# A change to a kernel

A Trainium2 kernel in raw Bass. Each change is traced through the code before it is run; then its result is given, and at the end why.

## The inputs

From the reference program:

~~~python
D_MODEL = 2048
BATCH = 1
SEQ = 256
DEPTH = 1
DN_HEADS = 8
DN_DK = 128
DN_DV = 128
CONV_W = 4
RET_HEADS = 8
RET_DK = 64
RET_DV = 128
CHUNK = 64
ROPE_BASE = 10000.0
N_KEYS = 128
N_EXPERTS = N_KEYS * N_KEYS
PK_HEADS = 8
PK_DQ = 256
PK_TOPK = 16
TOK_BLOCK = 128
PLE_DIM = 256
EPS = 1e-6
DN_QK = DN_HEADS * DN_DK
DN_V = DN_HEADS * DN_DV
CONV_CH = 2 * DN_QK + DN_V
RET_QK = RET_HEADS * RET_DK
RET_V = RET_HEADS * RET_DV
D_MIX = DN_V + RET_V
SPLIT_SIZES = (CONV_CH, DN_V, DN_HEADS, DN_HEADS, RET_QK, RET_QK, RET_V, RET_V)
IN_COLS = CONV_CH + DN_V + 2 * DN_HEADS + 2 * RET_QK + 2 * RET_V
kernel_name = "hybrid_deltanet_retention_peer_block"
_drawn_inputs = setup_inputs
def setup_inputs(seed: int = 0) -> dict:
    key = jax.random.key(seed)
    ks = jax.random.split(key, 24)
    f32 = jnp.float32
    def nrm(k, shape, scale):
        return jax.random.normal(k, shape, f32) * scale
    def gain(k, shape):
        return 1.0 + 0.02 * jax.random.normal(k, shape, f32)
    L = DEPTH
    x = nrm(ks[0], (BATCH, SEQ, D_MODEL), 1.0)
    p = nrm(ks[1], (L, BATCH, SEQ, PLE_DIM), 1.0)
    positions = (jax.random.randint(ks[2], (BATCH, 1), 0, 1024, dtype=jnp.int32)
                 + jnp.arange(SEQ, dtype=jnp.int32)[None, :])
    norm_mix = gain(ks[3], (L, D_MODEL))
    w_in = nrm(ks[4], (L, D_MODEL, IN_COLS), D_MODEL ** -0.5)
    conv_w = nrm(ks[5], (L, CONV_CH, CONV_W), CONV_W ** -0.5)
    a_log = jnp.log(jax.random.uniform(ks[6], (L, DN_HEADS), f32, 1.0, 16.0))
    dt = jnp.exp(jax.random.uniform(ks[7], (L, DN_HEADS), f32, math.log(1e-3), math.log(1e-1)))
    dt_bias = dt + jnp.log(-jnp.expm1(-dt))
    dn_norm = gain(ks[8], (L, DN_DV))
    ret_gn_w = gain(ks[9], (L, RET_V))
    ret_gn_b = nrm(ks[10], (L, RET_V), 0.02)
    w_out = nrm(ks[11], (L, D_MIX, D_MODEL), D_MIX ** -0.5)
    norm_ffn = gain(ks[12], (L, D_MODEL))
    w_pq = nrm(ks[13], (L, D_MODEL, PK_HEADS * PK_DQ), D_MODEL ** -0.5)
    sub_keys = nrm(ks[14], (L, PK_HEADS, 2, N_KEYS, PK_DQ // 2), (PK_DQ // 2) ** -0.5)
    expert_u = nrm(ks[15], (L, N_EXPERTS, D_MODEL), D_MODEL ** -0.5)
    expert_v = nrm(ks[16], (L, N_EXPERTS, D_MODEL), PK_HEADS ** -0.5)
    norm_ple = gain(ks[17], (L, D_MODEL))
    w_ple_gate = nrm(ks[18], (L, D_MODEL, D_MODEL), D_MODEL ** -0.5)
    w_ple_proj = nrm(ks[19], (L, PLE_DIM, D_MODEL), PLE_DIM ** -0.5)
    norm_final = gain(ks[20], (D_MODEL,))
    return {"x": x, "p": p, "positions": positions, "norm_mix": norm_mix, "w_in": w_in,
            "conv_w": conv_w, "a_log": a_log, "dt_bias": dt_bias, "dn_norm": dn_norm,
            "ret_gn_w": ret_gn_w, "ret_gn_b": ret_gn_b, "w_out": w_out, "norm_ffn": norm_ffn,
            "w_pq": w_pq, "sub_keys": sub_keys, "expert_u": expert_u, "expert_v": expert_v,
            "norm_ple": norm_ple, "w_ple_gate": w_ple_gate, "w_ple_proj": w_ple_proj,
            "norm_final": norm_final}
def setup_inputs(seed=0):
    import zlib
    import numpy as np
    out = dict(_drawn_inputs(seed))
    spreads = {}
    factors = {'dn_norm': 11.183,
     'ret_gn_w': 11.174,
     'ret_gn_b': 11.436,
     'norm_ffn': 7.489,
     'norm_ple': 64.0,
     'norm_final': 8.27}
    for name, (base, spread) in spreads.items():
        noise = np.random.default_rng([zlib.crc32(name.encode()), seed]).standard_normal(out[name].shape)
        drawn = base * np.exp(spread * noise) if base else spread * noise
        out[name] = __import__('jax').numpy.asarray(drawn.astype(out[name].dtype))
    for name, factor in factors.items():
        out[name] = (out[name] * factor).astype(out[name].dtype)
    return out
~~~

## The kernel

This version passes the check below. Parts that the changes do not touch are left out, as marked.

~~~python
from contextlib import ExitStack
import numpy as np
import concourse.bass as bass
from concourse import mybir
F32 = mybir.dt.float32
F32R = mybir.dt.float32r
BF16 = mybir.dt.bfloat16
I32 = mybir.dt.int32
U32 = mybir.dt.uint32
ALU = mybir.AluOpType
ACT = mybir.ActivationFunctionType
AX_X = mybir.AxisListType.X
ds = bass.ds
P = 128
SEQ = 256
TB = SEQ // P
D = 2048
DC = D // P
# ... lines 19 to 23 left out
N_KEYS = 128
# ... lines 25 to 33 left out
WEIGHINGS = TB * PK_HEADS // WEIGH_UNITS
GATE_TILES = 4
WEIGH_TILES = WEIGH_UNITS * UNIT_TILES + GATE_TILES
WEIGH_ROUNDS = WEIGH_TILES // 4
LAST_WEIGH = WEIGH_TILES * (WEIGHINGS - 1) + GATE_TILES
# ... lines 39 to 50 left out
TILE = 1024
RAW = 4
SPLIT = 2
CONV_CHUNKS = CONV_CH // P
RQK_CHUNKS = 2 * RET_HEADS * RET_DK // P
IN_CHUNKS = CONV_CHUNKS + RQK_CHUNKS
ROW_GROUPS = 6
T_ROW = 2 * IN_CHUNKS
FEW = 32
MANY = SEQ - FEW
# ... lines 61 to 67 stand in the diff
T_OUT = T_ROW + 8 * ROW_GROUPS
T_PQ = T_OUT + 8 * D // 512
PQ_CHUNKS = PK_HEADS * 2
T_U = T_PQ + 2 * PQ_CHUNKS
CHUNKS = N_KEYS
T_V = T_U + 2 * CHUNKS
T_PLE = T_V + 2 * CHUNKS
# ... lines 75 to 93 left out
    half = np.arange(HALF, dtype=np.float32)
# ... lines 95 to 111 left out
def build(nc, x, w_in_cols, w_in_rows, w_ab, w_out, w_pq, expert_u, expert_v, u_table, v_table, w_gate, w_ple, p_t,
          positions, norm_ffn, keep_c, mix_c, norm_cols, conv_cols, sub_keys_t, ab_cols, dn_norm, ret_gn_w,
          ret_gn_b, norm_final, out, h_spill, gate_map, few_picks, few_scales):
    with ExitStack() as ctx:
        def sb(name, shape, dt=F32):
            return ctx.enter_context(nc.sbuf_tensor(name, shape, dt))
        def sem(name):
            return ctx.enter_context(nc.semaphore(name))
        arena = sb("arena", [P, CHUNKS * SEQ])
        raw = sb("raw", [P, RAW, TILE])
        hi = sb("hi", [P, SPLIT, TILE], F32R)
        lo = sb("lo", [P, SPLIT, TILE], F32R)
        act_pair = sb("act_pair", [P, DC, 2 * SEQ], F32R)
        act_hi, act_lo = act_pair[:, :, 0:SEQ], act_pair[:, :, SEQ:2 * SEQ]
        pre = sb("pre", [P, 2, MANY])
# ... lines 127 to 139 left out
        ps = ctx.enter_context(nc.psum_tensor("ps", [P, 8, 512], F32))
        ident = keep[:, C_IDENT:C_IDENT + P]
        iota = keep[:, C_IOTA:C_IOTA + P]
        small = gate_in_sb[:].rearrange("p a b -> p (a b)")
        gb, tmp8, gate_t = small[:, 0:SEQ], small[:, SEQ:2 * SEQ], small[:, 2 * SEQ:3 * SEQ]
        ones_m = small[:, 896:1024]
        diag = small[:, 1024:1024 + TB * P].rearrange("p (b n) -> p b n", b=TB)
        place = small[:, 1280:1536].bitcast(U32).rearrange("p (u r) -> p u r", u=16)
# ... lines 148 to 153 stand in the diff
            v = arena[:, start:start + n]
            if len(shape) == 1:
                return v
            names = "abcd"[:len(shape)]
            return v.rearrange("p (" + " ".join(names) + ") -> p " + " ".join(names),
                               **dict(zip(names[1:], shape[1:])))
        xh = region(0, TB, D)
# ... lines 161 to 173 left out
        weights_landed = [sem(f"weights_landed{i}") for i in range(RAW)]
        hi_ready, lo_ready = sem("hi_ready"), sem("lo_ready")
        hi_used, lo_used = sem("hi_used"), sem("lo_used")
# ... lines 177 to 189 left out
        def load_tile(sp, n, slot, src, first=False):
            if not first:
                sp.wait_ge(lo_ready, n - RAW + 1)
            sp.dma_start(raw[:, slot, :], src).then_inc(weights_landed[slot], 16)
        def round_tile(act, n, slot, use, turn, first=False):
            act.wait_ge(weights_landed[slot], 16 * turn + 16)
            if not first:
                act.wait_ge(hi_used, n - SPLIT + 1)
                act.wait_ge(lo_ready, n - SPLIT + 1)
            act.activation(hi[:, use, :], raw[:, slot, :], ACT.Copy).then_inc(hi_ready, 1)
        def rest_tile(dve, n, slot, use, first=False):
            dve.wait_ge(hi_ready, n + 1)
            if not first:
# ... lines 203 to 208 stand in the diff
                    (base + k) // RAW + (per // RAW) * i)
        def pair_tile(pe, n, use, k, out_ap, turn=None, tokens=SEQ):
            def first_tokens(x):
                return x if tokens == SEQ else x.rearrange("p (h t) -> p h t", h=2)[:, :, 0:tokens]
            pe.wait_ge(hi_ready, n + 1)
            for d8 in range(8):
                d = 8 * k + d8
                if turn is not None:
                    wait_turned(pe, turn, d, 1)
                mm = pe.matmul(first_tokens(out_ap), hi[:, use, d8 * P:(d8 + 1) * P], first_tokens(act_pair[:, d, :]),
                               start=(d == 0), stop=False)
            mm.then_inc(hi_used, 1)
            pe.wait_ge(lo_ready, n + 1)
            for d8 in range(8):
                mm = pe.matmul(out_ap[:, 0:tokens], lo[:, use, d8 * P:(d8 + 1) * P], act_hi[:, 8 * k + d8, 0:tokens],
                               start=False, stop=(k == 1 and d8 == 7))
            mm.then_inc(lo_used, 1)
        def both_halves(bank):
            return ps[:, bank, :].rearrange("p (h t) -> p t h", h=2)
        def row_tile(pe, n, use, k, outs, last=7, turn=None, first_d=0):
            pe.wait_ge(hi_ready, n + 1)
            for tb in range(TB):
                for k2 in range(2):
                    if turn is not None and tb == 0:
                        wait_turned(pe, turn, 2 * k + k2, 4)
                    w, d, t = hi[:, use, k2 * 512:(k2 + 1) * 512], 2 * k + k2, slice(tb * P, tb * P + P)
                    pe.matmul(outs[tb], act_hi[:, first_d + d, t], w, start=(d == 0), stop=False)
                    mm = pe.matmul(outs[tb], act_lo[:, first_d + d, t], w, start=False, stop=False)
            mm.then_inc(hi_used, 1)
            pe.wait_ge(lo_ready, n + 1)
            for tb in range(TB):
                for k2 in range(2):
                    mm = pe.matmul(outs[tb], act_hi[:, first_d + 2 * k + k2, tb * P:tb * P + P],
                                   lo[:, use, k2 * 512:(k2 + 1) * 512], start=False,
                                   stop=(k == last and k2 == 1))
            mm.then_inc(lo_used, 1)
# ... lines 245 to 268 left out
        def gate_banks(parity):
            return ps[:, 6 - 2 * parity:8 - 2 * parity, :]
        def half_range(half):
            return range(DC) if half is None else range(8 * half, 8 * half + 8)
        def turned_rows(d, half):
            bank = d // 2 if half is None else 4 + d // 2 if half == 0 else d // 2 - 4
            return ps[:, bank, (d % 2) * SEQ:(d % 2 + 1) * SEQ]
        def pe_turn_half(pe, rows_ap, half):
            for b in range(4):
                for k in range(4):
                    d, tb = 8 * half + 2 * b + k // 2, k % 2
                    mm = pe.transpose(ps[:, 4 - 4 * half + b, k * P:(k + 1) * P], rows_ap[:, tb, d * P:(d + 1) * P], ident)
                mm.then_inc(turned, 1)
        def pe_turn(pe, rows_ap):
            for b in range(8):
                for k in range(4):
                    d, tb = 2 * b + k // 2, k % 2
                    mm = pe.transpose(ps[:, b, k * P:(k + 1) * P], rows_ap[:, tb, d * P:(d + 1) * P], ident)
# ... lines 287 to 289 left out
        def act_turn(act, turn, w, half=None, between={}):
            for d in half_range(half):
                if d in between:
                    between[d]()
                act.wait_ge(turned, 8 * turn + d // 2 + 1)
                src = turned_rows(d, half)
                act.activation(act_hi[:, d, :], src, ACT.Copy,
                               scale=turn_scale(w, d)).then_inc(act_hi_ready, 1)
        def dve_turn(dve, turn, w, half=None, between={}):
            for d in half_range(half):
                if d in between:
                    between[d]()
                dve.wait_ge(act_hi_ready, DC * turn + 2 * (d // 2) + 2)
                src = turned_rows(d, half)
                dve.scalar_tensor_tensor(act_lo[:, d, :], src, turn_scale(w, d),
                                         act_hi[:, d, :].bitcast(F32), ALU.mult, ALU.subtract).then_inc(act_lo_ready, 1)
        def wait_turned(pe, turn, d, banks):
            pe.wait_ge(act_lo_ready, DC * turn + (max(d + 1, 8) if turn == 3 else max(d + 1, 2 * banks)))
# ... lines 308 to 381 left out
        experts = region(0, CHUNKS, MANY)
        few_part = keep[:, C_IOTA:C_IOTA + 2 * FEW_STEPS]
        x_few, few_rows = region(CHUNKS * MANY, D), region(CHUNKS * SEQ - D, D)
        few_sum = x_few
        few_slots = [few_rows[:, 0:TILE], few_rows[:, TILE:D], region(4608, TILE), region(4608 + TILE, TILE)]
        v_cols = [small[:, 0:8 * MANY].rearrange("p (b t) -> p b t", b=8), region(CHUNKS * MANY - 2048, 8, MANY)]
# ... lines 388 to 413 left out
        few_done, few_pre, few_gelu = sem("few_done"), sem("few_pre"), sem("few_gelu")
# ... lines 415 to 450 left out
        def take_ple(dve, g):
            dve.wait_ge(lo_used, T_PLE + g + 1)
            dve.tensor_copy(ple[:, :, 512 * g:512 * (g + 1)],
                            ps[:, 2 - 2 * (g % 2):4 - 2 * (g % 2), :]).then_inc(taken, 1)
# ... lines 455 to 460 left out
        def _(sp):
# ... lines 462 to 476 left out
            sp.dma_start(gate_map.rearrange("(p a f) o -> p a (f o)", p=P, f=SPREAD),
                         zeros.unsqueeze(1).broadcast_to([P, CHUNKS * MANY // SPREAD, SPREAD])).then_inc(map_cleared, 16)
# ... lines 479 to 512 left out
        def _(act):
# ... lines 514 to 550 left out
            act.activation(ab_part(0), ab_w[:, 0:8], ACT.Copy).then_inc(ab_hi_ready, 1)
# ... lines 552 to 554 left out
            act.activation(ab_part(0), ab_w[:, 8:16], ACT.Copy).then_inc(ab_hi_ready, 1)
# ... lines 556 to 574 left out
            with act.Fori(0, 8) as p:
                for k in range(4):
# ... lines 577 to 580 left out
                    if k == 2:
                        act.wait_ge(qk_summed, p + 1)
                        act.activation(roots, ps[:, 5, :], ACT.Sqrt, bias=eps_c).then_inc(qk_root, 1)
# ... lines 584 to 597 left out
            def k_to_rows(b):
                for g in range(2):
                    act.wait_ge(kv_turned, 4 * b + 2 * g + 1)
                    act.activation(k_row[:, 2 * b + g], psg[:, 2 * g], ACT.Copy).then_inc(k_rows, 1)
            k_to_rows(0)
            for tb in range(TB):
                act.wait_ge(ret_out, tb + 1)
                act.activation(mixed[:, tb, 1024:2048], ps2[:, 2 + tb], ACT.Copy).then_inc(ret_copied, 1)
# ... lines 606 to 610 left out
            def copy_inner(level):
                for g in range(4):
                    act.wait_ge(inner_done, 4 * level + g - 3)
                    act.activation(inner[:, g], psg[:, g], ACT.Copy).then_inc(inner_copied, 1)
# ... lines 615 to 622 left out
            for k in range(2):
                round_tile(act, *tile_at(T_OUT, 0, 4, k))
            copy_inner(LEVELS - 1)
            act.wait_ge(blocks_ready, 4 * LEVELS)
            for j in range(8):
                e = act.activation(k_dec[:, j // 4, j % 4], k_row[:, j // 4, j % 4], ACT.Copy, scale=end_dec[:, j:j + 1])
# ... lines 629 to 631 left out
            act.activation(v_new[:, 1], psg[:, 1], ACT.Copy).then_inc(values_copied, 1)
            for g in range(2):
                act.wait_ge(state_done, g + 1)
                act.activation(state[:, g], psg[:, 4 + g], ACT.Copy).then_inc(state_copied, 1)
# ... lines 636 to 638 left out
            def copy_values(g):
                act.wait_ge(new_done, g + 3)
                act.activation(v_new[:, 2 + g], psg[:, 4 + g], ACT.Copy).then_inc(values_copied, 1)
            def scale_state(g):
                act.wait_ge(q_state, g + 1)
                for j in range(4):
                    h = 4 * g + j
                    e = act.activation(q_out[:, g, j], psg[:, 2 + g, j], ACT.Copy, scale=exp_g[:, 1, h:h + 1])
# ... lines 647 to 666 left out
            for j in range(4):
                e = act.activation(o_rows(3)[:, j], o_rows(3)[:, j], ACT.Copy, scale=o_stat[:, 1, 12 + j:13 + j])
# ... lines 669 to 671 left out
            def group_rounds(base, after, start=2):
                for n in range(4 * 8):
                    if n >= start:
                        round_tile(act, *tile_at(base + n // 4 * 4, 0, 4, n % 4))
# ... lines 676 to 683 left out
            for k in range(2):
                round_tile(act, *tile_at(T_PQ, 0, 4, k))
# ... lines 686 to 698 left out
            for k in range(2, 4):
                round_tile(act, *tile_at(T_PQ, 0, 4, k))
            def copy_scores(q):
                for tb in range(TB):
                    act.wait_ge(scores_done, TB * q + tb + 1)
                    act.activation(scores_quad[:, q, :, tb], ps[:, score_bank(q, tb), :].rearrange("p (j n) -> p j n", j=2),
                                   ACT.Copy).then_inc(scores_ready, 1)
            for i in range(1, PQ_CHUNKS // 2):
                for k in range(4):
                    round_tile(act, *tile_at(T_PQ, i, 4, k))
# ... lines 709 to 715 left out
            def expert_round(i, first=False):
                for c in range(2):
                    for k in range(2):
                        round_tile(act, *tile_at(T_U, i, 4, 2 * c + k))
                    if not first:
# ... lines 721 to 723 left out
            expert_round(0, first=True)
# ... lines 725 to 742 left out
            for g in range(FEW_GROUPS):
                at = slice(g * FEW, (g + 1) * FEW)
                expert_round(FEW_ROUND + g)
                act.dma_start(x_few[at], h_spill[MANY:SEQ, :]).then_inc(few_rows_in, 16)
# ... lines 747 to 757 left out
            with act.Fori(FEW_ROUND + 8, CHUNKS // 2) as i:
                expert_round(i)
            def stage_chunk(v, r, c, first=False):
                if not first:
                    hold(act, "act", lo_used, T_V + v - 3)
                act.activation(stages[c][:, 0:MANY].unsqueeze(1), experts[:, ds(4 * r + c, 1), :],
                               ACT.Copy).then_inc(stage_hi_ready, 1)
            def copy_half(half):
                for b in range(8):
                    if b < 7:
                        act.wait_ge(bank_done, 7 * half + b + 1)
                    else:
                        act.wait_ge(lo_used, T_V + CHUNKS * (half + 1))
                    act.activation(v_cols[half][:, b], ps[:, b, 0:MANY], ACT.Copy).then_inc(bank_copied, 1)
            def value_round(half, i, here, following, first=False, before=()):
                for c in range(4):
# ... lines 774 to 780 stand in the diff
                        stage_chunk(v + AHEAD, here, c + AHEAD)
                    elif following is not None:
                        if half == 0 and c == 4 - AHEAD and i is not G_BLOCKS - 1:
                            hold(act, "act", gated, i + 2)
                        stage_chunk(v + AHEAD, following, c + AHEAD - 4)
            act.wait_ge(gated, 1)
            for c in range(AHEAD):
                stage_chunk(c, 0, c, first=True)
            value_round(0, 0, 0, 1, first=True)
# ... lines 790 to 802 left out
            act.wait_ge(stage_lo_ready, CHUNKS + 33)
# ... lines 804 to 811 left out
            act.activation(act_hi[:, 8:10, :], p_rows, ACT.Copy).then_inc(p_hi_ready, 1)
            value_round(1, G_BLOCKS - 1, G_BLOCKS - 1, None)
            warm_root(act)
            act.wait_ge(stage_lo_ready, 2 * CHUNKS)
            act.dma_start(final_w, norm_final.partition_broadcast(P)).then_inc(final_landed, 16)
            round_tile(act, *tile_at(T_PLE, 0, 4, 0))
            copy_half(1)
            round_tile(act, *tile_at(T_PLE, 0, 4, 1))
# ... lines 820 to 822 left out
            round_tile(act, *tile_at(T_PLE, 0, 4, 2))
# ... lines 824 to 827 left out
            round_tile(act, *tile_at(T_PLE, 0, 4, 3))
            act_root(act, 1)
            round_tile(act, *tile_at(T_GATE, 0, 4, 0))
            act_turn(act, 3, 2, half=1)
            round_tile(act, *tile_at(T_GATE, 0, 4, 1))
            act.wait_ge(gate_scale_ready, 1)
            def sigmoid_group(g, parity):
                act.wait_ge(lo_used, T_GATE + 8 * g + 8)
# ... lines 836 to 842 left out
            for tb in (1, 0):
                if tb == 1:
                    act.wait_ge(gate_rows, 1)
                else:
                    act.wait_ge(lo_used, T_END)
# ... lines 848 to 857 left out
            act.activation(final[:, 1, 0:1536], final[:, 1, 0:1536], ACT.Copy, scale=stat[:, 9:10]).then_inc(parts_ready[1][0], 1)
        @block.vector
        def _(dve):
# ... lines 861 to 871 left out
            dve_turn(dve, 0, 0, between={8: lambda: rest_tile(dve, *tile_at(0, 0, 4, 0)[:3], first=True)})
            rest_tile(dve, *tile_at(0, 0, 4, 1)[:3], first=True)
            dve.wait_ge(keep_landed, 16)
            dve.wait_ge(conv_landed, 16)
            def convolve(c, parity):
# ... lines 877 to 879 left out
                dve.wait_ge(lo_used, 2 * c + 2)
# ... lines 881 to 888 left out
            def take_rqk(c, parity):
                dve.wait_ge(lo_used, 2 * c + 2)
                dve.tensor_reduce(rqk[:, ds(c - CONV_CHUNKS, 1), :], both_halves(parity).unsqueeze(1), AX_X,
                                  ALU.add).then_inc(taken, 1)
            def chunk_round(base, i, after, skip=0):
                for c in range(2):
                    for k in range(2)[skip * (1 - c):]:
                        rest_tile(dve, *tile_at(base, i, 4, 2 * c + k)[:3], first=start_of_stream(base, i, c))
# ... lines 897 to 902 left out
            def ab_rest(half):
                dve.wait_ge(ab_hi_ready, half + 1)
                dve.tensor_tensor(ab_part(1), ab_w[:, 8 * half:8 * half + 8], ab_part(0).bitcast(F32),
                                  ALU.subtract).then_inc(ab_lo_ready, 1)
# ... lines 907 to 912 left out
            def take_rows(g, parity):
                dve.wait_ge(lo_used, T_ROW + 8 * g + 8)
                dve.tensor_scalar(rows[:, ds(g, 1)].rearrange("p a b c -> p (a b) c"),
                                  ps[:, 2 - 2 * parity:4 - 2 * parity, :], 1.0, None, ALU.mult).then_inc(taken, 1)
            def group_round(base, i, take, first=False, skip=0, between={}):
                for g in range(2):
                    for k in range(8):
                        if 8 * g + k >= skip:
                            rest_tile(dve, *tile_at(base, i, 16, 8 * g + k)[:3])
                        if take and k == 1 and not (first and g == 0):
# ... lines 923 to 926 left out
            def gates_first():
                dve.tensor_copy(selector, ident[0:8, 0:8].unsqueeze(2).broadcast_to([8, 8, P])).then_inc(selector_ready, 1)
                dve.tensor_copy(tmp8[0:64, :], ps[0:64, 4, 0:SEQ]).then_inc(ab_copied, 1)
# ... lines 930 to 974 left out
            dve.tensor_copy(gcol, ps[:, 3, 0:80].rearrange("p (b c) -> p b c", b=2)).then_inc(decay_cols_ready, 1)
# ... lines 976 to 980 left out
            dve.tensor_tensor(end_dec, g_end, gcol[:, 0, 0:8], ALU.subtract).then_inc(decay_cols_ready, 1)
# ... lines 982 to 1037 left out
            def centre_ret(tb):
# ... lines 1039 to 1043 left out
                dve.tensor_tensor(r4[tb], r4[tb], over_head(0, tb), ALU.subtract).then_inc(ret_centered, 1)
# ... lines 1045 to 1078 left out
            def update_inverse(level, last=False, between={}):
                for g in range(4):
# ... lines 1081 to 1088 left out
                    else:
                        x = halves_of(inv_t[:, g], level, 1)
                        dve.tensor_tensor(x, x, change_t(g).rearrange("p j (b w) -> p j b w", w=w),
                                          ALU.subtract).then_inc(inv_updated, 1)
# ... lines 1093 to 1149 left out
            def take_out(g, parity):
                dve.wait_ge(lo_used, T_OUT + 8 * g + 8)
                dve.tensor_tensor(xh[:, :, ds(512 * g, 512)], ps[:, 2 - 2 * parity:4 - 2 * parity, :],
                                  xn[:, :, ds(512 * g, 512)], ALU.add).then_inc(taken, 1)
            dve.wait_ge(x_again, 16)
            group_round(T_OUT, 0, take_out, first=True, skip=2)
# ... lines 1156 to 1161 left out
            rest_tile(dve, *tile_at(T_PQ, 0, 4, 0)[:3])
            dve.wait_ge(lo_used, T_PQ)
            for tb in range(TB):
                dve.tensor_tensor(xh[:, tb, 1536:D], ps[:, tb, :], xn[:, tb, 1536:D], ALU.add).then_inc(last_added, 1)
# ... lines 1166 to 1174 left out
            rest_tile(dve, *tile_at(T_PQ, 0, 4, 1)[:3])
            def take_query(c, parity):
                dve.wait_ge(lo_used, T_PQ + 2 * c + 2)
# ... lines 1178 to 1181 left out
            def take_pre(c, parity):
                dve.wait_ge(lo_used, T_U + 2 * c + 2)
                dve.wait_ge(expert_bank, c + 1)
                dve.tensor_reduce(pre[:, parity, :], both_halves(U_BANK + parity)[:, 0:MANY, :], AX_X,
                                  ALU.add).then_inc(pre_ready, 1)
            def expert_tile(w, u, k):
                before = LAST_WEIGH - WEIGH_TILES * (WEIGHINGS - w)
                rest_tile(dve, *tile_at(T_U + before, u, UNIT_TILES, k)[:3])
# ... lines 1190 to 1247 left out
            def plain(start, stop):
                with dve.Fori(start // 2, stop // 2) as i:
                    for k in range(4):
                        rest_tile(dve, *tile_at(T_U, i, 4, k)[:3])
                        if k % 2 == 1:
                            take_pre(2 * i + (k - 3) // 2, (k - 3) // 2 % 2)
            def weigh(w):
                units = slice(WEIGH_UNITS * w, WEIGH_UNITS * (w + 1))
                first = (LAST_WEIGH - WEIGH_TILES * (WEIGHINGS - 1 - w) - GATE_TILES) // 2
                top_first = best_all[:, units, 0:1].broadcast_to([P, WEIGH_UNITS, TOPK])
                dve.tensor_tensor(gates3[:, units], best_all[:, units], top_first, ALU.subtract).then_inc(gates_in, 1)
                for tb in range(TB):
                    dve.tensor_scalar(place_f[:, tb::TB], picks_all[:, 1, units][:, tb::TB], float(MANY),
                                      keep[:, C_TOKEN + tb:C_TOKEN + tb + 1], ALU.mult, ALU.add)
                dve.drain()
                dve.scalar_tensor_tensor(place_f, picks_all[:, 0, units], float(N_KEYS * MANY), place_f, ALU.mult, ALU.add)
                dve.drain()
                dve.tensor_copy(place[:, units], place_f)
                if w == 0:
                    for k in range(1, 4):
                        rest_tile(dve, *tile_at(T_U, 0, 4, k)[:3])
                    take_pre(0, 0)
                else:
                    plain(first, first + GATE_TILES // 2)
# ... lines 1272 to 1279 left out
            def query_tile(u, k):
                n = PQ_CHUNKS + UNIT_TILES * 2 // 3 * u + 2 * (k // 3) + k % 3
                if k % 3 < 2:
                    rest_tile(dve, *tile_at(T_PQ, 0, 4, n)[:3])
# ... lines 1284 to 1288 left out
            rest_tile(dve, *tile_at(T_U, 0, 4, 0)[:3])
# ... lines 1290 to 1303 left out
            FEW_CHUNK = CHUNKS - 8
# ... lines 1305 to 1312 left out
            plain(FEW_CHUNK + 4, CHUNKS)
            def apply_gates(j):
                dve.wait_ge(map_landed[j % 2], 16 * (j // 2) + 16)
                a = experts[:, ds(G_CHUNKS * j, G_CHUNKS), :]
                dve.tensor_tensor(a, a, gate_in_sb[:, j % 2, 0:G_CHUNKS * MANY].rearrange("p (c t) -> p c t", c=G_CHUNKS),
                                  ALU.mult).then_inc(gated, 1)
            def few_half(n, q):
                r, c = n % FEW_STEPS, slice(TILE * q, TILE * (q + 1))
                slot, landed = few_slot(n, q)
                rows_in = few_slots[slot]
                dve.wait_ge(few_landed[slot], 16 * landed)
                if n < FEW_STEPS:
                    e = dve.tensor_tensor_reduce(rows_in, rows_in, x_few[:, c], 1.0, 0.0, ALU.mult, ALU.add,
                                                 few_part[:, 2 * r + q:2 * r + q + 1])
# ... lines 1327 to 1332 stand in the diff
            def few_sums():
                dve.drain()
                dve.tensor_reduce(few_act[:], few_part.rearrange("p (r q) -> p r q", q=2), AX_X,
                                  ALU.add).then_inc(few_pre, 1)
            def few_weigh():
                dve.wait_ge(few_gelu, 1)
                dve.tensor_tensor(few_act[:], few_act[:], few_gate, ALU.mult)
# ... lines 1340 to 1352 left out
            for k, (n, q) in enumerate(halves_v):
                FEW_AT[FEW_V_FROM + k * (FEW_V_TO - FEW_V_FROM) // len(halves_v)] = lambda n=n, q=q: few_half(n, q)
            def stage_rest(v):
                p, c = v % CHUNKS // 4, v % 4
                r = p if v < CHUNKS else p + next(moved for start, stop, moved in SECOND_ORDER if start <= p < stop)
                dve.wait_ge(stage_hi_ready, v + 1)
                dve.tensor_tensor(stages[c][:, MANY:2 * MANY].unsqueeze(1), experts[:, ds(4 * r + c, 1), :],
# ... lines 1360 to 1366 stand in the diff
                    stage_rest(v + AHEAD)
            def take_half(half):
                for b in range(8):
                    dve.wait_ge(bank_copied, 8 * half + b + 1)
                    dve.tensor_tensor(v_cols[half][:, b], ps[:, b, MANY:2 * MANY], v_cols[half][:, b],
                                      ALU.add).then_inc(v_taken, 1)
            apply_gates(0)
            for v in range(AHEAD):
                stage_rest(v)
            for j in range(G_BLOCKS):
                for c in range(4):
                    if c == 1 and j + 1 < G_BLOCKS:
                        if j == G_BLOCKS - 2:
                            dve.wait_ge(expert_bank, CHUNKS + 2)
                        apply_gates(j + 1)
                    value_tile(0, j, c)
                    if j == 0 and c == 0:
                        take_pre(CHUNKS - 1, 1)
                    few_work(0, j, c)
            for i in range(CHUNKS // 4):
# ... lines 1387 to 1389 left out
            def add_experts(half):
                for tb in range(TB):
                    dve.wait_ge(rows_done, TB * half + tb + 1)
                    dst = xh[:, tb, half * 1024:(half + 1) * 1024].rearrange("p (b n) -> p b n", b=2)
                    dve.tensor_tensor(dst, ps[:, 4 * half + 2 * tb:4 * half + 2 * tb + 2, :], dst,
# ... lines 1395 to 1399 left out
            dve.tensor_tensor(act_lo[:, 8:10, :], p_rows, act_hi[:, 8:10, :].bitcast(F32),
                              ALU.subtract).then_inc(p_lo_ready, 1)
            rest_tile(dve, *tile_at(T_PLE, 0, 4, 0)[:3])
# ... lines 1403 to 1405 left out
            rest_tile(dve, *tile_at(T_PLE, 0, 4, 1)[:3])
            add_experts(1)
            rest_tile(dve, *tile_at(T_PLE, 0, 4, 2)[:3])
# ... lines 1409 to 1411 left out
            rest_tile(dve, *tile_at(T_PLE, 0, 4, 3)[:3])
# ... lines 1413 to 1416 left out
            rest_tile(dve, *tile_at(T_GATE, 0, 4, 0)[:3])
            dve_turn(dve, 3, 2, half=1)
            rest_tile(dve, *tile_at(T_GATE, 0, 4, 1)[:3])
# ... lines 1420 to 1459 left out
        def _(pool):
# ... lines 1461 to 1467 left out
            for out_ap, quarter in ((turns, 0.25), (angle, 0.0)):
# ... lines 1469 to 1476 left out
                for part in TWO_PI_PARTS:
                    pool.tensor_scalar(trig_p, k, part, 1.0, ALU.mult, ALU.mult)
                    pool.drain()
                    pool.tensor_tensor(out_ap, src, trig_p, ALU.subtract)
# ... lines 1481 to 1505 left out
            for n in range(2 * FEW_STEPS):
                r, table = n % FEW_STEPS, u_table if n < FEW_STEPS else v_table
                for q in range(2):
                    slot, _ = few_slot(n, q)
                    m = 2 * (n - FEW_STEPS) + q
                    if m >= FEW_SLOTS:
                        pool.wait_ge(few_done, 2 * n + q - FEW_SLOTS + 1)
                    elif m >= 2:
                        pool.wait_ge(stage_lo_ready, CHUNKS + 14)
                    elif n >= 1:
                        pool.wait_ge(few_done, 2 * n + q - 1)
# ... lines 1517 to 1526 left out
        def _(pe):
            pe.wait_ge(keep_landed, 16)
            for tb in range(TB):
                for b in range(8):
                    if b % 2 == 0:
                        pe.wait_ge(rows_scaled, 4 * tb + b // 2 + 1)
                    for k in range(tb, 4, 2):
                        d = 2 * b + k // 2
                        mm = pe.transpose(ps[:, b, k * P:(k + 1) * P], xh[:, tb, d * P:(d + 1) * P], ident)
                    if tb == 1:
                        mm.then_inc(turned, 1)
            def pair_chunk(base, i, c, turn=None, bank=0, between=None, tokens=SEQ):
                for k in range(2):
                    n, _, use, _ = tile_at(base, i, 4, 2 * c + k)
                    pair_tile(pe, n, use, k, ps[:, bank + c, :], turn=turn, tokens=tokens)
                    if between and k == 0:
                        between()
            pair_chunk(0, 0, 0, turn=0)
            pair_chunk(0, 0, 1)
            def ab_products(half):
                pe.wait_ge(ab_hi_ready, half + 1)
                pe.wait_ge(ab_lo_ready, half + 1)
                for d8 in range(8):
                    d, o = 8 * half + d8, ps[0:64, 4, 0:SEQ]
# ... lines 1551 to 1562 left out
            def last_gate_tiles():
                tiles = [tile_at(T_GATE, 1, 16, 8 + k) for k in (6, 7)]
                for tb in (1, 0):
                    o, t = gate_banks(1)[:, tb], slice(tb * P, tb * P + P)
                    for k, (n, _, use, _) in zip((6, 7), tiles):
                        pe.wait_ge(hi_ready, n + 1)
# ... lines 1569 to 1572 left out
                        if tb == 0:
                            mm.then_inc(hi_used, 1)
                        pe.wait_ge(lo_ready, n + 1)
# ... lines 1576 to 1578 left out
                        if tb == 0:
                            mm.then_inc(lo_used, 1)
                    if tb == 1:
                        mm.then_inc(gate_rows, 1)
            def row_groups(base, count, taken_before, turn=None, between=None, bank=0, last_tiles=None):
                def row_round(i, turn):
                    for g in range(2):
                        pe.wait_ge(taken, taken_before - 1 + 2 * i + g)
                        for k in range(8 if last_tiles is None or i == 0 or g == 0 else 6):
                            n, _, use, _ = tile_at(base, i, 16, 8 * g + k)
                            row_tile(pe, n, use, k, [ps[:, bank + 2 - 2 * g + tb, :] for tb in range(TB)],
                                     turn=turn if g == 0 else None)
# ... lines 1591 to 1599 left out
            def sum_squares(i, k):
                if not (isinstance(i, int) and i == 0) and k % 4 == 1:
                    p = 4 * i - 4 + k // 4
                    pe.wait_ge(qk_squared, p + 1)
                    pe.matmul(ps[:, 5, :], ones_m, squares, start=True, stop=True).then_inc(qk_summed, 1)
# ... lines 1605 to 1607 left out
            for b in range(TB):
                mm = pe.transpose(ps[:, 3, 40 * b:40 * b + 40], gb[0:40, b * P:(b + 1) * P], ident[0:40, 0:40])
# ... lines 1610 to 1625 left out
            for h in range(RET_HEADS):
# ... lines 1627 to 1633 left out
                for m, (c0, c1), at in ((0, (0, SEQ), 0), (1, (P, SEQ), SEQ)):
                    for x12 in range(2):
                        mm = pe.matmul(ps[:, 4 + h % 4, at:at + c1 - c0], rot[rowsl, 2 + x12, g, m * P:(m + 1) * P],
# ... lines 1637 to 1647 left out
            for tb in range(TB):
                for h in range(RET_HEADS):
                    o = ps[:, 4 + 2 * tb + h // 4, (h % 4) * P:(h % 4 + 1) * P]
# ... lines 1651 to 1742 left out
            row_groups(T_OUT, D // 512, IN_CHUNKS + ROW_GROUPS, turn=1)
            pe.wait_ge(last_added, TB)
            for tb in range(TB):
                for b in range(8):
                    if b % 2 == 0:
                        pe.wait_ge(query_scaled, 4 * tb + b // 2 + 1)
                    for k in range(tb, 4, 2):
                        d = 2 * b + k // 2
                        mm = pe.transpose(ps[:, b, k * P:(k + 1) * P], xn[:, tb, d * P:(d + 1) * P], ident)
                    if tb == 1:
                        mm.then_inc(turned, 1)
            pair_chunk(T_PQ, 0, 0, turn=2)
            pair_chunk(T_PQ, 0, 1)
            def score_keys(q):
# ... lines 1757 to 1759 left out
                for tb in range(TB):
                    for k in range(4):
                        hp = 4 * q + k
                        mm = pe.matmul(ps[:, score_bank(q, tb), k * P:(k + 1) * P], query_t[:, hp, tb * P:(tb + 1) * P],
# ... lines 1764 to 1772 left out
            def expert_round(i):
                for c in range(2):
                    if not (isinstance(i, int) and i == 0):
                        pe.wait_ge(pre_ready, 2 * i + c - 1)
                    pair_chunk(T_U, i, c, bank=U_BANK, tokens=MANY,
                               between=(lambda: score_keys(3)) if isinstance(i, int) and c == 0 else None)
            expert_round(0)
# ... lines 1780 to 1799 stand in the diff
                        if first and c == 0 and half == 1:
# ... lines 1801 to 1812 stand in the diff
                if half == 1:
                    pe.wait_ge(v_taken, 16)
                for tb in range(TB):
                    if tb == 1:
                        pe.wait_ge(selector_few_ready, 1)
                        pe.wait_ge(few_done, 4 * FEW_STEPS)
                        for q in range(2):
# ... lines 1820 to 1822 left out
                            pe.matmul(ps[:, 4 * half + 2 + q, :], selector_few, few_sum[:, c], start=True, stop=False,
                                      skip_group_check=True)
                    n = P if tb == 0 else FEW_FROM
                    for b in range(8):
                        if half == 0 and b % 4 == 0:
                            pe.wait_ge(v_taken, 8 + 2 * tb + b // 4 + 1)
                        o, v = ps[0:n, 4 * half + 2 * tb + b // 4, (b % 4) * P:(b % 4 + 1) * P], v_cols[half][:, b, tb * P:tb * P + n]
# ... lines 1830 to 1834 left out
            def ple_tile(g):
                n, _, use, _ = tile_at(T_PLE, 0, 4, g)
                pe.wait_ge(taken, TAKEN_H0 if g < 2 else TAKEN_H + g - 1)
                row_tile(pe, n, use, 0, [ps[:, 2 - 2 * (g % 2) + tb, :] for tb in range(TB)], last=0, first_d=8)
            for half in range(2):
                value_round(half, 0, first=True)
                with pe.Fori(1, CHUNKS // 4 - 1) as i:
                    value_round(half, i)
                value_round(half, CHUNKS // 4 - 1, chunks=3)
# ... lines 1844 to 1855 left out
            row_groups(T_GATE, D // 512, TAKEN_PLE, turn=3, bank=4, last_tiles=last_gate_tiles)
_OUTS = [((1, SEQ, D), "float32")]
def kernel(**inputs):
# ... lines 1859 to 1880 left out
    arrays = {
# ... lines 1882 to 1887 left out
        "expert_u": u.transpose(1, 2, 4, 3, 0).reshape(2 * CHUNKS, P, TILE),
        "expert_v": a["expert_v"][0].reshape(P, CHUNKS, 2, TILE).transpose(2, 1, 0, 3).reshape(2 * CHUNKS, P, TILE),
# ... lines 1890 to 1913 left out
    args.append(nc.dram_tensor("gate_map", (P * CHUNKS * MANY, 1), F32, kind="Internal").ap())
# ... lines 1915 to 1919 left out
~~~

## The check

Each version is built for the chip and then run in the instruction-level simulator with its race detector on. The run must end, and the outputs must be finite and agree with the reference within bounds. A version can fail by a data race, a semaphore race, a deadlock, NaN or inf, wrong values, a read of memory that it has not written, or a refusal by the build. The simulator fills memory that was never written with NaN and refuses most reads of bytes that still belong to an earlier tile. The race detector takes semaphore waits and drains, with what follows from them, as order. Queue order serves between TensorE's matmuls and transposes, except in the row-tile case below; on another engine it does not order a compute instruction's write after an earlier compute instruction's read, whatever the distance. It also counts as data races, when nothing orders them, two engines on one PSUM bank and 32-partition quadrant, reads included; two matmuls from different row tiles of one tiling mode into one bank and quadrant; and two Pool instructions in which different Q7 cores both read or both write the same 16 partitions, the cores being counted from each operand's start partition. A wait on an engine's compute instruction covers its earlier compute instructions. Most reads of SBUF or PSUM bytes last written under another tensor's name are refused, padding included.

## Change 1, to the kernel above

~~~diff
--- before.py
+++ after.py
@@ -61,7 +61,8 @@
 FEW_GROUPS = P // FEW
 FEW_STEPS = PK_HEADS * TOPK // FEW_GROUPS
 FEW_FROM = P - FEW
-AHEAD = 2
+AHEAD = 1
+V_SPLIT = 4
 FEW_SLOTS = 4
 H_PIECES = 8
 AB_ROUND = IN_CHUNKS // 2 - 2
@@ -148,6 +149,9 @@
         gates_out = small[:, 1536:1792].rearrange("p (u r) -> p u r", u=16)
         zeros = stage[:, 1, :].bitcast(F32)
         ids = small[:, 0:2 * P].bitcast(U32).rearrange("p (q u r) -> p q u r", q=2, u=PK_HEADS)
+        more = [act_pair[:, d:d + 2, :].rearrange("p a n -> p (a n)") for d in (2, 4, 10, 12)]
+        v_hi = [hi[:, 0, :], hi[:, 1, :], more[0], more[2]]
+        v_lo = [lo[:, 0, :], lo[:, 1, :], more[1], more[3]]
         stages = [stage[:, 0, 0:2 * MANY], stage[:, 1, 0:2 * MANY], act_pair[:, 0, 0:2 * MANY], act_pair[:, 1, 0:2 * MANY]]
         def region(start, *shape):
             n = int(np.prod(shape))
@@ -203,6 +207,15 @@
                 dve.wait_ge(lo_used, n - SPLIT + 1)
             dve.tensor_tensor(lo[:, use, :], raw[:, slot, :], hi[:, use, :].bitcast(F32),
                               ALU.subtract).then_inc(lo_ready, 1)
+        def round_value(act, n, c, turn, behind):
+            act.wait_ge(weights_landed[c], 16 * turn + 16)
+            act.wait_ge(hi_used, n - behind + 1)
+            act.wait_ge(lo_ready, n - behind + 1)
+            act.activation(v_hi[c], raw[:, c, :], ACT.Copy).then_inc(hi_ready, 1)
+        def rest_value(dve, n, c, behind):
+            dve.wait_ge(hi_ready, n + 1)
+            dve.wait_ge(lo_used, n - behind + 1)
+            dve.tensor_tensor(v_lo[c], raw[:, c, :], v_hi[c].bitcast(F32), ALU.subtract).then_inc(lo_ready, 1)
         def tile_at(base, i, per, k):
             assert base % RAW == 0 and per % RAW == 0
             return (base + k + per * i, (base + k) % RAW, (base + k) % SPLIT,
@@ -774,7 +787,7 @@
                     v = CHUNKS * half + 4 * i + c
                     if c in before:
                         before[c]()
-                    round_tile(act, T_V + v, c % RAW, c % SPLIT, T_V // RAW + CHUNKS // RAW * half + i)
+                    round_value(act, T_V + v, c, T_V // RAW + CHUNKS // RAW * half + i, SPLIT if first else V_SPLIT)
                     if first and c < 2:
                         gelu_chunk(CHUNKS - 2 + c, c)
                     if c < 4 - AHEAD:
@@ -1327,6 +1340,7 @@
                 elif r == 0:
                     e = dve.tensor_scalar(few_sum[:, c], rows_in, few_act[:, 0:1], None, ALU.mult)
                 else:
+                    dve.wait_ge(few_done, 2 * n + q - 1)
                     e = dve.scalar_tensor_tensor(few_sum[:, c], rows_in, few_act[:, r:r + 1], few_sum[:, c],
                                                  ALU.mult, ALU.add)
                 e.then_inc(few_done, 1)
@@ -1360,7 +1374,7 @@
                                   stages[c][:, 0:MANY].unsqueeze(1).bitcast(F32), ALU.subtract).then_inc(stage_lo_ready, 1)
             def value_tile(half, i, c, between=None):
                 v = CHUNKS * half + 4 * i + c
-                rest_tile(dve, T_V + v, c % RAW, c % SPLIT)
+                rest_value(dve, T_V + v, c, SPLIT if v < V_SPLIT else V_SPLIT)
                 if between is not None:
                     between()
                 if v + AHEAD < 2 * CHUNKS:
@@ -1780,20 +1794,20 @@
             with pe.Fori(1, CHUNKS // 2) as i:
                 expert_round(i)
             def last_chunk(half):
-                v, c, use = CHUNKS * (half + 1) - 1, 3, 3 % SPLIT
+                v, c = CHUNKS * (half + 1) - 1, 3
                 pe.wait_ge(hi_ready, T_V + v + 1)
                 pe.wait_ge(stage_lo_ready, v + 1)
                 pe.wait_ge(lo_ready, T_V + v + 1)
                 for b in range(8):
-                    mm = pe.matmul(ps[:, b, 0:2 * MANY], hi[:, use, b * P:(b + 1) * P], stages[c],
+                    mm = pe.matmul(ps[:, b, 0:2 * MANY], v_hi[c][:, b * P:(b + 1) * P], stages[c],
                                    start=False, stop=False, skip_group_check=True)
                     if b == 7:
                         mm.then_inc(hi_used, 1)
-                    pe.matmul(ps[:, b, 0:MANY], lo[:, use, b * P:(b + 1) * P], stages[c][:, 0:MANY],
+                    pe.matmul(ps[:, b, 0:MANY], v_lo[c][:, b * P:(b + 1) * P], stages[c][:, 0:MANY],
                               start=False, stop=False, skip_group_check=True).then_inc(bank_done if b < 7 else lo_used, 1)
             def value_round(half, i, first=False, chunks=4):
                 for c in range(chunks):
-                    v, use = CHUNKS * half + 4 * i + c, c % SPLIT
+                    v = CHUNKS * half + 4 * i + c
                     pe.wait_ge(hi_ready, T_V + v + 1)
                     pe.wait_ge(stage_lo_ready, v + 1)
                     for b in range(8):
@@ -1801,12 +1815,12 @@
                             pe.wait_ge(v_taken, b + 1)
                         if first and c == 0 and half == 0 and b >= U_BANK:
                             pe.wait_ge(pre_ready, CHUNKS - 1 + b - U_BANK)
-                        mm = pe.matmul(ps[:, b, 0:2 * MANY], hi[:, use, b * P:(b + 1) * P], stages[c],
+                        mm = pe.matmul(ps[:, b, 0:2 * MANY], v_hi[c][:, b * P:(b + 1) * P], stages[c],
                                        start=(first and c == 0), stop=False, skip_group_check=True)
                     mm.then_inc(hi_used, 1)
                     pe.wait_ge(lo_ready, T_V + v + 1)
                     for b in range(8):
-                        mm = pe.matmul(ps[:, b, 0:MANY], lo[:, use, b * P:(b + 1) * P], stages[c][:, 0:MANY],
+                        mm = pe.matmul(ps[:, b, 0:MANY], v_lo[c][:, b * P:(b + 1) * P], stages[c][:, 0:MANY],
                                        start=False, stop=False, skip_group_check=True)
                     mm.then_inc(lo_used, 1)
             def expert_rows(half):
~~~

### Trace

1. Hunks in order.
- Constants: `AHEAD` 2 to 1, new `V_SPLIT = 4`.
- `more`: four views of `act_pair`, rows d..d+1 for d = 2, 4, 10, 12, flattened to 1024 columns. `v_hi` and `v_lo` each have four buffers: `hi`/`lo` slots 0 and 1, then `more[0]`, `more[2]` (hi) and `more[1]`, `more[3]` (lo).
- New `round_value` (ACT) and `rest_value` (DVE), with waits on `hi_used`, `lo_ready`, `lo_used` at distance `behind`.
- ACT value round: calls `round_value`, behind 2 if `first`, else 4.
- `few_half`: new `dve.wait_ge(few_done, 2 * n + q - 1)`.
- DVE `value_tile`: calls `rest_value`.
- PE `last_chunk` and `value_round`: operands from `v_hi[c]`, `v_lo[c]`.

2. Shapes and legality. `act_pair` is `[P, DC, 2 * SEQ]` = 16 rows of 512 F32R, so `act_pair[:, d:d + 2, :]` is contiguous and flattens to 1024, the width of `raw[:, c, :]` and of `hi[:, 0, :]`. The PE slice `v_hi[c][:, b * P:(b + 1) * P]` reaches 1024 at b = 7. Dtype is F32R as before, and DVE reads it through `.bitcast(F32)`. All are SBUF with partition start 0, and no memory is added. Closed.

3. Overlap in `act_pair`. `stages[2]`, `stages[3]` take rows 0 and 1; `more` takes 2-3, 4-5, 10-11, 12-13. The PLE input is `act_hi[:, 8:10, :]`, rows 8-9, and `row_tile(..., first_d=8)` with k = 0 reads rows 8, 9. All disjoint. Whether a tensor defined on the omitted lines also lies in `act_pair` is not shown.

4. First writes into `more`: does PE still read the old activations? For c = 2, n = T_V+2, behind = 2, ACT waits `hi_used >= T_V+1`, so PE has finished the hi products of value tile 0, which it issues after all T_U tiles. A wait covers earlier PE instructions, so the pair products that read rows 2-3 are finished. For c = 3 the value is T_V+2. DVE's `v_lo[2]` waits `lo_used >= T_V+1`. With behind = 4 the waits would have admitted T_V-1, which is still inside T_U; the `first` choice and `v < V_SPLIT` prevent that on both engines.

5. First use of `hi[0]`, `hi[1]`: n = T_V waits `hi_used >= T_V-1`, so tile T_V-2, the last user of slot 0, is consumed; n = T_V+1 waits T_V likewise. Same as `round_tile`.

6. Steady state, v = 4: ACT waits `hi_used >= T_V+1` and `lo_ready >= T_V+1`, so tile 0's hi was read by PE and by DVE. DVE waits `lo_used >= T_V+1`, so `lo[0]` is free. Middle v = 130 (c = 2): the last user is 126, and both waits are for T_V+127. The half boundary continues the count, 128 after 124, same c. Last v = 255: T_V+252. DVE's loops are Python ranges, so `v < V_SPLIT` is an integer test. Every reuse is closed.

7. Return to two buffers: T_PLE tile 0 uses `hi[0]`, last used by value tile 252 = T_PLE-4, and `round_tile` waits `hi_used >= T_PLE-1`. T_PLE+1 waits T_PLE. Stronger than needed.

8. Turn 3 overwrites rows 2-5 and 10-13. `act_turn` waits `turned`, incremented by PE transposes; if those follow the value matmuls (the call sites of half 0 are omitted), the wait covers PE's reads and, through PE's `lo_ready` wait, DVE's writes. Half 0's `turned_rows` uses banks 4-7, which the value sums occupy until half 1 ends, so it cannot come earlier.

9. `AHEAD = 1` on ACT: before the loop only chunk 0 is staged with `first=True`. In the round, c = 0, 1, 2 stage c+1 of `here`; c = 3 stages chunk 0 of `following`. The test `c == 4 - AHEAD` is now c = 3, so `hold(act, "act", gated, i + 2)` precedes the first read of block i+1. Chunk 1 now takes the non-first path, holding `lo_used >= T_V-2`. Chunk 2 holds T_V-1: the T_U tiles through T_V-2 are done, and T_V-2 is the reader of rows 0-1 in the last chunk. DVE's `range(AHEAD)` and `stage_rest(v + AHEAD)` agree: 0, then 1, 2, up to 255 at v = 254.

10. Does the start deadlock? PE tile 0 waits at b >= `U_BANK` for `pre_ready` up to 128, i.e. `take_pre(127)`. DVE does that after `value_tile(0, 0, 0)`, which now contains `stage_rest(1)`, needing `stage_hi_ready >= 2`. ACT gives it in round c = 0, after `round_value(T_V)` and `gelu_chunk(126)`. The input of chunk 126 comes from `plain(..., CHUNKS)`, whose last k = 3 does `take_pre(126)`, before the value phase. The hold T_V-2 is met by T_U work. So ACT reaches chunk 1, DVE goes on to `take_pre(127)`, and PE and `gelu_chunk(127)` proceed.

11. Half boundary: PE tile 128 waits `v_taken`, from DVE `take_half(0)`, from ACT `copy_half(0)`, from PE's last chunk 127. DVE stages 127 at tile 126 and ACT stages it at round 126. The holds ACT meets before round 128+c are at most `lo_used >= T_V+125+c`, so T_V+128 at c = 3, which PE reaches without `v_taken`. Rounding waits only got looser.

12. Who waits on a count of stages? `act.wait_ge(stage_lo_ready, CHUNKS + 33)` sits after omitted lines. With one chunk of lead, ACT has staged 4r+1 chunks after r rounds of half 1; r = 8 gives exactly 33, and any later place gives more. Pool waits `stage_lo_ready >= CHUNKS + 14`, now reached at DVE tile 12 rather than 11; whether some `few_half` needing slots 2, 3 is scheduled before that depends on `FEW_V_FROM`, which is omitted. `2 * CHUNKS` comes after all rounds. No stall follows from the printed lines.

13. Lost same-engine cover on DVE. Previously the `lo_used` wait at n-1 meant PE had seen DVE's tile n-2; now it reaches n-4, though `stage_hi_ready` through ACT's hold reaches v-3. The page on VectorE says its drain does not make a same-engine read after write safe, so `few_sum` needs an order. The new wait for 2n+q-1 means that item 2n+q-2, which is (n-1, q), is done: exactly the writer of `few_sum[:, c]`. It is met by earlier increments, so it cannot hang. For r = 0 the reads of `x_few` precede the `dve.drain()` in `few_sums`; whether `few_act` from `few_weigh` is separated rests on omitted lines.

14. Another such pair: `apply_gates(j+1)` then `stage_rest` of block j+1. DVE waits `stage_hi_ready`, ACT staged after the `gated` hold, and `gated` is the write's own increment. Ordered. The stage rewrite by DVE follows ACT's `lo_used` hold. Raw slots are freed by `lo_ready`, unchanged.

15. Weighing: no fault stands on printed lines. Remaining risks are the omitted few-row schedule against `CHUNKS + 14`, the place of the `CHUNKS + 33` wait, and weaker cover for `few_act`. The riskiest new access is ACT writing `more[0]` over rows 2-3, closed by `act.wait_ge(hi_used, n - behind + 1)` with behind = 2 in the first round. The forecast is a pass.

Verdict before the run: it passes the check (chance of passing: 77 in 100).

### Result

The version passed the check. It also gave the right result on a Trainium2 chip.

## Why change 1 passed

A near version failed with a data race:

~~~text
RaceCondition: Single-core race (core 0)
READ(arena) without proper synchronization with prior op WRITE(arena) which is DVE instruction #2000, but this READ is only synchronized with DVE instructions through #1998.
Prior Instruction I-7756 : DVE TensorScalarPtr wait:S[few_landed0]>=528 out=[dt.float32@arena_set+28672:[[32768, 128], [1, 1024]]] in=[dt.float32@arena_set+30720:[[32768, 128], [1, 1024]], dt.float32@few_act_set:[[32, 128], [1, 1]]] op0=AluOpType.mult reverse0=False op1=AluOpType.bypass reverse1=False apply_transpose=False is_tensor_scalar_addr=False is_scalar_tensor_tensor=False is_tensor_tensor_scan=False negate_second_output=False  update:S[few_done]++1
[cut]
~~~

From that version to this one:

~~~diff
--- before.py
+++ after.py
@@ -1341,4 +1341,5 @@
                     e = dve.tensor_scalar(few_sum[:, c], rows_in, few_act[:, 0:1], None, ALU.mult)
                 else:
+                    dve.wait_ge(few_done, 2 * n + q - 1)
                     e = dve.scalar_tensor_tensor(few_sum[:, c], rows_in, few_act[:, r:r + 1], few_sum[:, c],
                                                  ALU.mult, ALU.add)
~~~

The weak place is the running sum in `few_half`. For r above 0, `scalar_tensor_tensor` reads and rewrites `few_sum[:, c]`, which DVE wrote one step earlier. The VectorE page says that the engine's drain does not make such a same-engine read safe.

In the kernel before the change, `rest_tile` waited `lo_used >= n - 1`. PE had then consumed tile n-2, so DVE's work up to that tile was finished. That likely covered the earlier sum; the `FEW_AT` spacing is left out. `rest_value` now waits only `n - 3`, and the wait for a staged chunk reaches back only to tile v-3.

The near version's message names the write: column 28672 is CHUNKS * MANY, the first half of `few_sum`, made from 30720, slot 0. It is a plain multiply, so it is the r = 0 branch, n = 32, q = 0. The cut message does not print the reader; it is likely n = 33, q = 0. It was ordered only through #1998, and the write is #2000.

The added `dve.wait_ge(few_done, 2 * n + q - 1)` is 65 there. The write is item 64 counted from zero, so its own increment brings `few_done` to 65, and the wait covers exactly that write.

The new buffers are guarded separately by the `behind` waits of 2, then 4.

The trace in hindsight. The forecast was right. Step 13 decided it: it saw the cover on DVE grow weaker and tied the new wait to item 2n+q-2, the writer of the same half. Steps 4 to 7 closed buffer reuse.

Step 15 put `more[0]` first as the riskiest access; the near version's run shows `few_sum` to be the tight one. Steps 8, 11, 12 and 13 leaned on left-out call sites and schedule, and step 10's 128 on an unprinted `U_BANK`. The pass settles, for the simulator, the doubts over `CHUNKS + 14`, `CHUNKS + 33` and `few_act`.

To carry over. When a deeper buffer rotation loosens a wait, check same-engine read-after-write chains that the old, tighter wait had covered by the way, and count that any new wait reaches the exact writer.
